# Layer 0's down projection moved to seven-product form for one more chunk, with the modulation-column work spread anew over the chunks and a new ordering edge on its VectorE reduction

A Trainium2 kernel in Tile, reviewed for correctness before it was run.

## The reference

~~~python
import math
import jax, jax.numpy as jnp
from jax import lax
import numpy as np
D_MODEL = 1024
BATCH = 1
SEQ = 512
DEPTH = 2
HEAD_DIM = 64
HEADS_A = 8
VDIM_A = 2 * HEAD_DIM
WIDTH_A = HEADS_A * VDIM_A
DILATED_GROUPS = ((128, 1), (512, 4), (2048, 16))
N_GROUPS_B = 3
HEADS_PER_GROUP_B = 4
HEADS_B = N_GROUPS_B * HEADS_PER_GROUP_B
WIDTH_B = HEADS_PER_GROUP_B * HEAD_DIM
D_FF = 4 * D_MODEL
ROPE_THETA = 500000.0
ROT_FRACTION = 4
Q_BLOCK = 128
EPS = 1e-6
NEG_INF = -1e30
Q_A_COLS = HEADS_A * 2 * HEAD_DIM
K_A_COLS = HEADS_A * 2 * HEAD_DIM
V_A_COLS = HEADS_A * VDIM_A
QKV_B_COLS = HEADS_B * HEAD_DIM
GATE_COLS = 2 * D_MODEL
IN_COLS = Q_A_COLS + K_A_COLS + V_A_COLS + 3 * QKV_B_COLS + GATE_COLS
IN_SPLITS = (
    Q_A_COLS,
    Q_A_COLS + K_A_COLS,
    Q_A_COLS + K_A_COLS + V_A_COLS,
    Q_A_COLS + K_A_COLS + V_A_COLS + QKV_B_COLS,
    Q_A_COLS + K_A_COLS + V_A_COLS + 2 * QKV_B_COLS,
    Q_A_COLS + K_A_COLS + V_A_COLS + 3 * QKV_B_COLS,
)
kernel_name = "hybrid_diffattn_dilated_encoder"
def rms_norm(x, g):
    xf = x.astype(jnp.float32)
    y = xf * lax.rsqrt(jnp.mean(xf * xf, axis=-1, keepdims=True) + EPS)
    return (y * g.astype(jnp.float32)).astype(x.dtype)
def rope_tables(positions):
    rot = HEAD_DIM // ROT_FRACTION
    inv_freq = ROPE_THETA ** (-jnp.arange(0, rot, 2, dtype=jnp.float32) / rot)
    ang = positions.astype(jnp.float32)[..., None] * inv_freq
    return jnp.cos(ang), jnp.sin(ang)
def apply_rope(x, cos, sin):
    half = cos.shape[-1]
    bshape = cos.shape[:2] + (1,) * (x.ndim - 3) + (half,)
    cs = cos.reshape(bshape).astype(x.dtype)
    sn = sin.reshape(bshape).astype(x.dtype)
    x1, x2, rest = x[..., :half], x[..., half:2 * half], x[..., 2 * half:]
    return jnp.concatenate([x1 * cs - x2 * sn, x2 * cs + x1 * sn, rest], axis=-1)
def diff_attention(q, k, v, lam):
    b, s, h, _, dh = q.shape
    nq = s // Q_BLOCK
    scale = dh ** -0.5
    qb = q.reshape(b, nq, Q_BLOCK, h, 2, dh).transpose(1, 0, 3, 4, 2, 5)
    kt = k.transpose(0, 2, 3, 1, 4)
    vt = v.transpose(0, 2, 1, 3)
    def block(qblk):
        sc = jnp.einsum('bhcqd,bhckd->bhcqk', qblk, kt).astype(jnp.float32) * scale
        p = jax.nn.softmax(sc, axis=-1)
        w = p[:, :, 0] - lam * p[:, :, 1]
        return jnp.einsum('bhqk,bhkd->bhqd', w.astype(vt.dtype), vt)
    o = lax.map(block, qb)
    return o.transpose(1, 0, 3, 2, 4).reshape(b, s, h, 2 * dh)
def dilated_window_attention(q, k, v, dilation, side):
    b, s, h, dh = q.shape
    L = s // dilation
    nb = -(-L // side)
    Lp = nb * side
    def split(t):
        return t.reshape(b, L, dilation, h, dh).transpose(0, 2, 3, 1, 4)
    qs = jnp.pad(split(q), ((0, 0),) * 3 + ((0, Lp - L), (0, 0)))
    pad_kv = ((0, 0),) * 3 + ((side, Lp - L + side), (0, 0))
    kp = jnp.pad(split(k), pad_kv)
    vp = jnp.pad(split(v), pad_kv)
    def band(t):
        return jnp.concatenate(
            [t[..., j * side:j * side + Lp, :].reshape(b, dilation, h, nb, side, dh) for j in range(3)],
            axis=-2)
    kb, vb = band(kp), band(vp)
    qb = qs.reshape(b, dilation, h, nb, side, dh)
    sc = jnp.einsum('bghnqd,bghnkd->bghnqk', qb, kb).astype(jnp.float32) * (dh ** -0.5)
    blk = jnp.arange(nb)[:, None, None]
    qpos = blk * side + jnp.arange(side)[None, :, None]
    kpos = blk * side - side + jnp.arange(3 * side)[None, None, :]
    valid = (jnp.abs(qpos - kpos) <= side) & (kpos >= 0) & (kpos < L)
    sc = jnp.where(valid, sc, NEG_INF)
    lse = jax.nn.logsumexp(sc, axis=-1)
    p = jnp.exp(sc - lse[..., None])
    o = jnp.einsum('bghnqk,bghnkd->bghnqd', p.astype(v.dtype), vb)
    o = o.reshape(b, dilation, h, Lp, dh)[..., :L, :].transpose(0, 3, 1, 2, 4).reshape(b, s, h, dh)
    lse = lse.reshape(b, dilation, h, Lp)[..., :L].transpose(0, 3, 1, 2).reshape(b, s, h)
    return o, lse
def setup_inputs(seed: int = 0) -> dict:
    key = jax.random.key(seed)
    ks = jax.random.split(key, 20)
    D = D_MODEL
    nrm = lambda k, shape, s: jax.random.normal(k, shape, jnp.float32) * s
    x = nrm(ks[0], (BATCH, SEQ, D), 1.0)
    c = nrm(ks[1], (BATCH, D), 1.0)
    offsets = jax.random.randint(ks[2], (BATCH, 1), 0, 1024, dtype=jnp.int32)
    positions = (jnp.arange(SEQ, dtype=jnp.int32)[None, :] + offsets).astype(jnp.int32)
    return {
        "x": x,
        "c": c,
        "positions": positions,
        "ada_w": nrm(ks[3], (DEPTH, D, 6 * D), D ** -0.5),
        "ada_b": nrm(ks[4], (DEPTH, 6 * D), 0.02),
        "norm_mix_g": 1.0 + nrm(ks[5], (DEPTH, D), 0.02),
        "norm_mlp_g": 1.0 + nrm(ks[6], (DEPTH, D), 0.02),
        "w_in": nrm(ks[7], (DEPTH, D, IN_COLS), D ** -0.5),
        "qk_gain_a": 1.0 + nrm(ks[8], (DEPTH, 2, HEAD_DIM), 0.02),
        "lambda_a": nrm(ks[9], (DEPTH, 4, HEAD_DIM), 0.1),
        "subln_g_a": 1.0 + nrm(ks[10], (DEPTH, VDIM_A), 0.02),
        "qk_gain_b": 1.0 + nrm(ks[11], (DEPTH, 2, HEAD_DIM), 0.02),
        "w_branch_a": nrm(ks[12], (DEPTH, WIDTH_A, D), WIDTH_A ** -0.5),
        "w_branch_b": nrm(ks[13], (DEPTH, WIDTH_B, D), WIDTH_B ** -0.5),
        "gate_bias": nrm(ks[14], (DEPTH, GATE_COLS), 0.02),
        "w_out": nrm(ks[15], (DEPTH, D, D), D ** -0.5),
        "w_mlp_up": nrm(ks[16], (DEPTH, D, D_FF), D ** -0.5),
        "w_mlp_down": nrm(ks[17], (DEPTH, D_FF, D), D_FF ** -0.5),
    }
def reference(x, c, positions, ada_w, ada_b, norm_mix_g, norm_mlp_g, w_in, qk_gain_a,
              lambda_a, subln_g_a, qk_gain_b, w_branch_a, w_branch_b, gate_bias, w_out,
              w_mlp_up, w_mlp_down):
    b, s, _ = x.shape
    cos, sin = rope_tables(positions)
    cond = jax.nn.silu(c)
    for l in range(DEPTH):
        mod = (cond @ ada_w[l] + ada_b[l])[:, None, :]
        shift_m, scale_m, gate_m, shift_f, scale_f, gate_f = jnp.split(mod, 6, axis=-1)
        h = rms_norm(x, norm_mix_g[l]) * (1.0 + scale_m) + shift_m
        proj = h @ w_in[l]
        qa, ka, va, qb, kb, vb, gates = jnp.split(proj, IN_SPLITS, axis=-1)
        qa = apply_rope(rms_norm(qa.reshape(b, s, HEADS_A, 2, HEAD_DIM), qk_gain_a[l, 0]), cos, sin)
        ka = apply_rope(rms_norm(ka.reshape(b, s, HEADS_A, 2, HEAD_DIM), qk_gain_a[l, 1]), cos, sin)
        va = va.reshape(b, s, HEADS_A, VDIM_A)
        lam_init = 0.8 - 0.6 * math.exp(-0.3 * l)
        lv = lambda_a[l].astype(jnp.float32)
        lam = jnp.exp(jnp.sum(lv[0] * lv[1])) - jnp.exp(jnp.sum(lv[2] * lv[3])) + lam_init
        oa = diff_attention(qa, ka, va, lam)
        oa = (rms_norm(oa, subln_g_a[l]) * (1.0 - lam_init)).reshape(b, s, WIDTH_A)
        qb = apply_rope(rms_norm(qb.reshape(b, s, N_GROUPS_B, HEADS_PER_GROUP_B, HEAD_DIM), qk_gain_b[l, 0]), cos, sin)
        kb = apply_rope(rms_norm(kb.reshape(b, s, N_GROUPS_B, HEADS_PER_GROUP_B, HEAD_DIM), qk_gain_b[l, 1]), cos, sin)
        vb = vb.reshape(b, s, N_GROUPS_B, HEADS_PER_GROUP_B, HEAD_DIM)
        outs, lses = [], []
        for g, (window, dilation) in enumerate(DILATED_GROUPS):
            o_g, lse_g = dilated_window_attention(qb[:, :, g], kb[:, :, g], vb[:, :, g],
                                                  dilation, window // (2 * dilation))
            outs.append(o_g)
            lses.append(lse_g)
        wgt = jax.nn.softmax(jnp.stack(lses, axis=0), axis=0)
        ob = jnp.sum(wgt[..., None].astype(x.dtype) * jnp.stack(outs, axis=0), axis=0)
        ob = ob.reshape(b, s, WIDTH_B)
        g_a, g_b = jnp.split(jax.nn.sigmoid(gates + gate_bias[l]), 2, axis=-1)
        y = (g_a * (oa @ w_branch_a[l]) + g_b * (ob @ w_branch_b[l])) @ w_out[l]
        x = x + gate_m * y
        h = rms_norm(x, norm_mlp_g[l]) * (1.0 + scale_f) + shift_f
        x = x + gate_f * (jnp.square(jax.nn.relu(h @ w_mlp_up[l])) @ w_mlp_down[l])
    return x
_drawn_inputs = setup_inputs
def setup_inputs(seed=0):
    import zlib
    import numpy as np
    out = dict(_drawn_inputs(seed))
    spreads = {}
    factors = {'norm_mix_g': 8.0,
     'norm_mlp_g': 2.74,
     'qk_gain_a': 8.0,
     'lambda_a': 8.0,
     'subln_g_a': 8.0,
     'qk_gain_b': 8.0,
     'gate_bias': 8.0}
    for name, (base, spread) in spreads.items():
        noise = np.random.default_rng([zlib.crc32(name.encode()), seed]).standard_normal(out[name].shape)
        drawn = base * np.exp(spread * noise) if base else spread * noise
        out[name] = __import__('jax').numpy.asarray(drawn.astype(out[name].dtype))
    for name, factor in factors.items():
        out[name] = (out[name] * factor).astype(out[name].dtype)
    return out
~~~

## The kernel before

This version passed the check below.

Parts that the change does not touch are left out, as marked.

~~~python
import math
from contextlib import ExitStack
import numpy as np
import concourse.bass as bass
import concourse.tile as tile
from concourse import mybir
from concourse._compat import with_exitstack
F32 = mybir.dt.float32
R32 = mybir.dt.float32r
BF = mybir.dt.bfloat16
I32 = mybir.dt.int32
AF = mybir.ActivationFunctionType
OP = mybir.AluOpType
AX = mybir.AxisListType
DEPTH = 2
D = 1024
NT = 4
KT = 8
HEADS = 8
NFF = 32
FCH = 4
EPS = 1e-6
NEG = -1e30
ROT = 16
THETA = 500000.0
NB_Q = 14
# ... lines 27 to 33 left out
def trunk(ctx, tc, x, c, pos, cols, rows, ada_w, w_qkv, w_gate, w_ba, w_bb, w_out, w_up, w_down, out):
    nc = tc.nc
    pool = lambda name, bufs=1, space=bass.MemoryType.SB: ctx.enter_context(
        tc.tile_pool(name=name, bufs=bufs, space=space))
    PS = bass.MemoryType.PSUM
# ... lines 39 to 52 left out
    def nosync(after, before):
        tc.add_manual_dep(after.ins, before.ins.name,
                          mybir.DependencyInfo(mybir.DependencyClass.NoSync,
                                               mybir.DependencyReason.DATA), reason="order")
    small = lambda shape, name: smallp.tile(shape, F32, name=name, tag="s")
    ordered = {"on": False}
    floor = [None]
    class Ordered:
        def __init__(self, eng):
            self.eng, self.last = eng, None
        def __getattr__(self, name):
            f = getattr(self.eng, name)
            def call(*a, **k):
                ins = f(*a, **k)
                if ordered["on"] and self.last is not None:
                    nosync(ins, self.last)
                self.last = ins
                return ins
            return call
    T_, V_, S_, G_ = Ordered(nc.tensor), Ordered(nc.vector), Ordered(nc.scalar), Ordered(nc.gpsimd)
    E_ = Ordered(nc.sync)
    matmul = T_.matmul
    transpose = T_.transpose
    big = lambda shape, dt, name: bigp.tile(shape, dt, name=name, tag="big")
    turns = [0]
    def acc(wide=True):
        turns[0] += 1
        if wide and turns[0] % 5 >= 2:
            return ssp.tile([128, 512], F32, name="acc", tag="s")
        return accp.tile([128, 512], F32, name="acc", tag="acc")
    tps = lambda: tpp.tile([128, 4, 128], F32, name="tp", tag="tp")
    cbc = consts.tile([128, D], F32, name="cbc")
    crow = rawp.tile([128, D], F32, name="crow", tag="raw")[0:1]
    E_.dma_start(crow, c)
    post = consts.tile([128, NT], I32, name="post")
    nc.scalar.dma_start(post, pos)
    colt = consts.tile([128, DEPTH, 81], F32, name="colt")
    nc.scalar.dma_start(colt, cols)
    gains = consts.tile([128, DEPTH, 2, 2, 64], F32, name="gains")
    adab = [colt[:, l, 0:48] for l in range(DEPTH)]
    gnorm = {(l, m): colt[:, l, 48 + 8 * m:56 + 8 * m] for l in range(DEPTH) for m in range(2)}
    gb = [colt[:, l, 64:80] for l in range(DEPTH)]
    modT = [consts.tile([128, 48], F32, name=f"modT{l}") for l in range(DEPTH)]
    sg = consts.tile([128, DEPTH], F32, name="sg")
    nlam = consts.tile([128, DEPTH], F32, name="nlam")
    ii = sp.tile([128, 128], F32, name="ii", tag="y")
    G_.iota(ii, pattern=[[-1, 128]], base=0, channel_multiplier=1, allow_small_or_imprecise_dtypes=True)
    identr = consts.tile([128, 128], R32, name="identr")
    V_.tensor_scalar(identr, ii, 0.0, None, op0=OP.is_equal)
    ident = identr.bitcast(F32)
    ones = sp.tile([1, 128], F32, name="ones", tag="y")
    V_.memset(ones, 1.0)
    half_neg = consts.tile([128, 8], F32, name="half_neg")
    V_.memset(half_neg, -0.5)
    sqs = [consts.tile([128, 4, 65], F32, name=f"sq{i}") for i in range(2)]
    for sq in sqs:
        V_.memset(sq[:, :, 64:65], EPS)
    sqn = [0]
    xr = {}
    def load_x(t, src):
        xt = big([128, D], F32, "xt")
        E_.dma_start(xt, src[t])
        return xt
    def ada(l, j, far=False, pool_=False, aside=False):
        if aside:
            raw = pp.tile([128, D], F32, name="raw", tag="p")
        else:
            raw = big([128, D], F32, "raw") if far else rawp.tile([128, D], F32, name="raw", tag="raw")
        E_.dma_start(raw, ada_w[l, j])
        m, bias = modT[l][:, j:j + 1], adab[l][:, j:j + 1]
        def add():
            S_.activation(raw, raw, AF.Copy, accum_out=m)
            V_.tensor_add(m, m, bias)
        if pool_:
            G_.tensor_mul(raw, raw, cbc)
            return add
        else:
            ins = V_.tensor_tensor_reduce(raw, raw, cbc, 1.0, bias, OP.mult, OP.add, m)
            if floor[0] is not None:
                nosync(ins, floor[0])
    lam_init = [0.8 - 0.6 * math.exp(-0.3 * l) for l in range(DEPTH)]
    def lambdas():
        lamt = sp.tile([128, DEPTH, 2, 2, 64], F32, name="lamt", tag="f512", bufs=6)
        E_.dma_start(lamt, bass.AP(tensor=rows.tensor, offset=rows.offset + 512, ap=[[0, 128], [1, 512]]))
        for l in range(DEPTH):
            d2 = small([128, 2], "d2")
            lj = sp.tile([128, 2, 64], F32, name="lj", tag="y")
            V_.tensor_mul(lj, lamt[:, l, :, 0], lamt[:, l, :, 1])
            V_.reduce_sum(d2, lj, axis=AX.X)
            e2 = small([128, 2], "e2")
            S_.activation(e2, d2, AF.Exp)
            V_.tensor_sub(nlam[:, l:l + 1], e2[:, 1:2], e2[:, 0:1])
            V_.tensor_scalar(nlam[:, l:l + 1], nlam[:, l:l + 1], -lam_init[l], None, op0=OP.add)
            V_.tensor_scalar(sg[:, l:l + 1], colt[:, l, 80:81], 1.0 - lam_init[l], None, op0=OP.mult)
    magic = 1.5 * 2.0 ** 23
    sn = consts.tile([128, NT, 8], F32, name="sn")
    cs = consts.tile([128, NT, 8], F32, name="cs")
    nsn = consts.tile([128, NT, 8], F32, name="nsn")
    def angles():
        posf = small([128, NT], "posf")
        V_.tensor_copy(posf, post)
        inv_freq = (THETA ** (-np.arange(0, ROT, 2) / ROT)).astype(np.float32)
        kt4 = sp.tile([128, 4, NT, 8], F32, name="kt4", tag="y")
        kk, ka, kb, ang = (kt4[:, i] for i in range(4))
        for i in range(8):
            V_.tensor_scalar(ang[:, :, i], posf, float(inv_freq[i]), None, op0=OP.mult)
        V_.tensor_scalar(kk, ang, 1.0 / (2.0 * math.pi), magic, op0=OP.mult, op1=OP.add)
        V_.tensor_scalar(kk, kk, -magic, None, op0=OP.add)
        V_.tensor_scalar(ka, kk, 1.0 / 2048.0, magic, op0=OP.mult, op1=OP.add)
        V_.tensor_scalar(ka, ka, -magic, 2048.0, op0=OP.add, op1=OP.mult)
        V_.tensor_sub(kb, kk, ka)
        for cp in _pi_parts():
            for kx in (ka, kb):
                V_.scalar_tensor_tensor(ang, kx, -float(cp), ang, op0=OP.mult, op1=OP.add)
        lim = 3.1415925
        V_.tensor_scalar(ang, ang, lim, -lim, op0=OP.min, op1=OP.max)
        V_.scalar_tensor_tensor(kk, ang, -1.0, ang, op0=OP.mult, op1=OP.min)
        V_.tensor_scalar(kk, kk, math.pi / 2.0, None, op0=OP.add)
        def sines():
            S_.activation(sn, ang, AF.Sin)
            S_.activation(cs, kk, AF.Sin)
            V_.tensor_scalar(nsn, sn, -1.0, None, op0=OP.mult)
        return sines
    GT = consts.tile([128, NT, 4, 64], F32, name="GT")
    ST = consts.tile([128, NT, 2, 4, 16], F32, name="ST")
    def tables(l):
        g = gains[:, l]
        G_.tensor_scalar(g[:, :, 0], g[:, :, 0], 0.125, None, op0=OP.mult)
        g4 = g.rearrange("p a b d -> p (a b) d")
        G_.tensor_copy(GT, g4[:, None].to_broadcast([128, NT, 4, 64]))
        for hf in range(2):
            G_.tensor_mul(
                GT[:, :, :, 8 * hf:8 * hf + 8],
                g4[:, None, :, 8 * hf:8 * hf + 8].to_broadcast([128, NT, 4, 8]),
                cs[:, :, None].to_broadcast([128, NT, 4, 8]))
            for ab in range(2):
                for qk in range(2):
                    G_.tensor_mul(
                        ST[:, :, ab, 2 * qk:2 * qk + 2, 8 * hf:8 * hf + 8],
                        g[:, ab, qk, 8 - 8 * hf:16 - 8 * hf][:, None, None].to_broadcast([128, NT, 2, 8]),
                        (nsn, sn)[hf][:, :, None].to_broadcast([128, NT, 2, 8]))
    mask0 = consts.tile([128, 7, 128], BF, name="mask0")
    mask12 = consts.tile([128, 2, 128], BF, name="mask12")
    def masks():
        ii = sp.tile([128, 128], F32, name="ii", tag="y")
        G_.iota(ii, pattern=[[-1, 128]], base=0, channel_multiplier=1, allow_small_or_imprecise_dtypes=True)
        mf = pp.tile([128, 7, 128], F32, name="mf", tag="p")
        G_.iota(mf, pattern=[[-1, 7], [-4, 128]], base=3, channel_multiplier=4,
# ... lines 201 to 210 left out
    def split_w(src, n=1024, scale=None, eng=None, spare=False):
        raw = rawp.tile([128, 1024], F32, name="raw", tag="raw")
# ... lines 213 to 215 left out
        else:
            hi, lo = (wp.tile([128, 1024], R32, name=n_, tag=n_) for n_ in ("wh", "wl"))
        if scale is None:
            S_.activation(hi[:, :n], raw[:, :n], AF.Copy)
            (eng or V_).tensor_sub(lo[:, :n], raw[:, :n], hi[:, :n].bitcast(F32))
        else:
            S_.activation(hi[:, :n], raw[:, :n], AF.Copy, scale=scale)
            V_.scalar_tensor_tensor(lo[:, :n], raw[:, :n], scale, hi[:, :n].bitcast(F32),
# ... lines 224 to 232 left out
    def square(xt, ms, hf):
        junk = sp.tile([128, 512], BF, name="junk", tag="f512", bufs=6)
        S_.activation(junk, xt[:, 512 * hf:512 * hf + 512], AF.Square, scale=1.0 / 32.0, accum_out=ms[:, hf:hf + 1])
    def norm(l, m, t, xt, ms, aT, pairs):
# ... lines 237 to 244 left out
        def turn(qs=range(2)):
# ... lines 246 to 248 left out
            for q in qs:
# ... lines 250 to 252 left out
                h32 = sp.tile([128, 4, 128], F32, name="h32", tag="f512", bufs=6)
# ... lines 254 to 262 left out
    def order(on):
        ordered["on"] = on
        if on:
            for e in (T_, V_, S_, G_, E_):
                e.last = None
        else:
            floor[0] = V_.last
    def affine(l, m):
        aT = small([128, KT], "aT")
# ... lines 272 to 274 left out
    def grow(l, m):
        g = pp.tile([128, D], F32, name="grow", tag="p")
        before = T_.last
        for q in range(2):
            tp = tps()
            for k in range(4):
                j = 24 * m + 16 + 4 * q + k
                ins = transpose(tp[:, k], modT[l][:, j:j + 1].to_broadcast([128, 128]), ident)
                if before is not None:
                    nosync(ins, before)
            S_.activation(g[:, 512 * q:512 * q + 512], tp.rearrange("p a b -> p (a b)"), AF.Copy)
        return g
    def qkv(l, p, ab, hT):
        w, kv, sts = [], [], []
        def outer(kt):
            if kt == 0:
                begin()
                for t in range(NT):
                    pool_, tag = ((ssp, "s"), (ssp, "s"), (ssp, "s"), (pvp, "pv"))[t]
                    sts[t]["ps"] = pool_.tile([128, 512], F32, name="acc", tag=tag)
# ... lines 295 to 302 left out
        def begin():
            kv.extend([big([128, 2, 512], R32, "q2"), big([128, 2, 512], R32, "k2"),
                       big([128, 2, 512], R32, "kl"),
                       halfp.tile([128, NT, 128], F32, name="v", tag="half")])
            G_.memset(kv[2][64:128, 0].bitcast(F32), 0.0)
            G_.memset(kv[2][0:64, 1].bitcast(F32), 0.0)
        def slot(t):
# ... lines 310 to 312 left out
            def part(k0, k1, f=None):
# ... lines 314 to 317 left out
                for kt in range(k0, k1):
                    wh, wl = w[kt // 2]
                    cw = slice(384 * (kt % 2), 384 * (kt % 2) + 384)
                    mm3(st["ps"][:, :384], hT[kt][0][:, tk], hT[kt][1][:, tk], wh[:, cw], wl[:, cw],
                        kt == 0, kt == KT - 1)
                if k1 == KT and f is not None:
                    f(st["ps"][:, 384:512])
            def post1():
# ... lines 326 to 335 left out
                y = st["y"] = sp.tile([128, 4, 64], F32, name="y", tag="y")
# ... lines 337 to 339 left out
                sw = sp.tile([128, 4, 2, 8], F32, name="sw")
# ... lines 341 to 344 left out
            def post2():
                y = st["y"]
                T = sp.tile([128, 12, 64], R32, name="T", tag="T", bufs=3)
# ... lines 348 to 354 left out
            def turn():
                q2, k2, kl, _ = kv
                T = st["T"]
# ... lines 358 to 382 left out
    def att_a(l, kv, oaT):
        st = {}
        def begin():
            st["pv"] = pvp.tile([128, NT, 128], F32, name="pv", tag="pv")
            st["r"] = small([128, NT, 2], "r0")
        def tile_(t):
            u = {}
            qt = slice(128 * t, 128 * t + 128)
            def score():
# ... lines 392 to 394 left out
                p = u["p"] = pp.tile([128, 2, 512], F32, name="p", tag="p")
                sm = u["sm"] = small([128, 2], "sm")
                ss = [ssp.tile([128, 512], F32, name="s", tag="s") for _ in range(2)]
# ... lines 398 to 408 left out
            def turn():
# ... lines 410 to 412 left out
                u["wT"] = sp.tile([128, 4, 128], F32, name="wT", tag="f512", bufs=6)
# ... lines 414 to 417 left out
            def leave():
                pv = st["pv"]
                if t == 0:
                    st["so"] = small([128, NT], "so")
                    st["o"] = sp.tile([128, NT, 128], F32, name="o", tag="f512", bufs=6)
# ... lines 423 to 428 left out
            return {"score": (0, score), "mix": (0, mix), "turn": (2, turn), "value": (2, value),
                    "leave": (3, leave)} | ({"out": (4, lambda: to_T(st["o"], oaT))} if t == NT - 1 else {})
        def after():
            r0, so, o = st["r"][:, :, 0], st["so"], st["o"]
# ... lines 433 to 438 left out
    def att_b(kvs, obT):
        st = {}
        def begin():
            st["pv"] = pvp.tile([128, NT, 2, 64], F32, name="pvb", tag="pv")
            st["sum"] = small([128, NT, 2], "sall")
        def tile_(t, hd):
            u = {}
            qt = slice(128 * t, 128 * t + 128)
            hc = slice(64 * hd, 64 * hd + 64)
            def score():
                if t == 0 and hd == 0:
                    begin()
                s0 = ssp.tile([128, 512], F32, name="s0", tag="s")
                s1 = ssp.tile([128, 512], F32, name="s1", tag="s")
                scores(s0, hd, qt, kvs[0], slice(0, 512))
                for g in (1, 2):
                    scores(s1[:, 128 * g - 128:128 * g], hd, qt, kvs[g], qt)
                e = u["e"] = pp.tile([128, 6, 128], F32, name="e", tag="p")
                n1 = small([128, 1], "n1")
                n2 = small([128, 1], "n2")
                V_.tensor_tensor_reduce(
                    e[:, 0:4].rearrange("p a b -> p (a b)"), s0,
                    mask0[:, 3 - t:7 - t].rearrange("p a b -> p (a b)"),
                    -1.0, 1e38, OP.add, OP.min, n1)
                V_.tensor_tensor_reduce(
                    e[:, 4:6].rearrange("p a b -> p (a b)"), s1[:, 0:256],
                    mask12.rearrange("p a b -> p (a b)"), -1.0, n1, OP.add, OP.min, n2)
                last_exp[0] = S_.activation(e, e, AF.Exp, bias=n2, scale=-1.0,
                                                   accum_out=st["sum"][:, t, hd:hd + 1])
            def turn():
                u["wT"] = []
                for a, n in ((0, 4), (4, 2)):
                    tp = tps()
                    for k in range(n):
                        transpose(tp[:, k], u["e"][:, a + k], ident)
                    wt = sp.tile([128, 4, 128], F32, name="wT", tag="f512", bufs=6)
                    S_.activation(wt[:, :n], tp[:, :n], AF.Copy)
                    u["wT"].append(wt)
            def value():
                pv = st["pv"]
                for k in range(4):
                    matmul(pv[:, t, hd], u["wT"][0][:, k], kvs[0][3][:, k, hc], start=k == 0, stop=False)
                for g in (1, 2):
                    matmul(pv[:, t, hd], u["wT"][1][:, g - 1], kvs[g][3][:, t, hc],
                           start=False, stop=g == 2)
            return {"score": (0, score), "turn": (1, turn), "value": (1, value)} | (
                {"leave": (2, after), "out": (3, lambda: to_T(st["o"], obT))}
                if t == NT - 1 and hd == 1 else {})
        def after():
            rb = small([128, NT, 2], "rb")
            V_.reciprocal(rb, st["sum"])
            o = st["o"] = sp.tile([128, NT, 128], F32, name="ob", tag="f512", bufs=6)
            V_.tensor_mul(o.rearrange("p t (a d) -> p t a d", a=2), st["pv"],
                                 rb[:, :, :, None].to_broadcast([128, NT, 2, 64]))
        return [tile_(t, hd) for t in range(NT) for hd in range(2)]
    def proj_T(w, kts, srcT, o=None):
        ps = acc() if o is None else o
        for i, kt in enumerate(kts):
            wh, wl, c0 = w[i]
            cw = slice(c0, c0 + 128)
            mm3(ps, wh[:, cw], wl[:, cw], srcT[kt][:, 0], srcT[kt][:, 1], i == 0, i == len(kts) - 1)
        return ps
    HI = V_
    NRAW = 3
    SPILL = 2
    POOLED = (2, 5)
    spilled = dram.tile([KT, 2, 128, 512], F32, name="spilled")
    EARLY = 3
    LAG = 2
    STRIDE = 2
    WIDE = ([*range(18, 25)], [*range(13), *range(18, 25)])
    POST = 90
    TURN = 18
    FIRST = 0
    AHEAD = 4
    SEVEN = (6, 7)
    def halves(hT):
        pairs = [[big([128, 2, 512], R32, "hT") for _ in range(2)] for _ in range(KT // 2)]
        hT.extend((pairs[kt // 2][0][:, kt % 2], pairs[kt // 2][1][:, kt % 2]) for kt in range(KT))
        return pairs
    def prepare(l):
        hT = []
        return hT, [qkv(l, p, int(p < 6), hT) for p in range(NB_Q)]
    def first_norm():
        nT = [big([128, 2, 512], F32, "nT") for _ in range(4)]
        rs, ns = {}, {}
        def scale(t):
            ms = small([128, 2], "ms")
            rs[t] = small([128, 1], "rs")
            if t < 2:
                for hf in range(2):
                    square(xr[t], ms, hf)
                rsq(rs[t], ms)
            else:
                junk = pp.tile([128, D], F32, name="junk", tag="p")
                V_.tensor_tensor_reduce(junk, xr[t], xr[t], 1.0 / D, EPS, OP.mult, OP.add, ms[:, 0:1])
                G_.tensor_tensor(rs[t], ms[:, 0:1], half_neg[:, :1], op=OP.pow)
        def scaled(t):
            ns[t] = pp.tile([128, D], F32, name="n", tag="p")
            V_.tensor_scalar(ns[t], xr[t], rs[t], None, op0=OP.mult)
        def turn(t):
            for q in range(2):
                tp = tps()
                for k in range(4):
                    transpose(tp[:, k], ns[t][:, (4 * q + k) * 128:(4 * q + k + 1) * 128], ident)
                for i in range(2):
                    S_.activation(nT[2 * q + i][:, :, 128 * t:128 * t + 128], tp[:, 2 * i:2 * i + 2], AF.Copy)
        return nT, scale, scaled, turn
    def first_products(nT, turn, hT, pieces, gslots):
        aT = small([128, KT], "aT")
        gdone = [0] * len(gslots)
        def scales(kt):
            ada(0, 8 + kt, True)
        def rest(kt):
            add = ada(0, kt, True, kt in POOLED)
            if kt % 2 == 0:
                pieces[0]["load"](kt // 2)
            if add is not None:
                add()
        scales(0)
        rest(0)
        turn(3)
        for kt in range(KT):
            V_.scalar_tensor_tensor(aT[:, kt:kt + 1], modT[0][:, 8 + kt:9 + kt], 1.0,
                                    gnorm[0, 0][:, kt:kt + 1], op0=OP.add, op1=OP.mult)
            h32 = sp.tile([128, 512], F32, name="h32", tag="f512", bufs=6)
            S_.activation(h32, nT[kt // 2][:, kt % 2], AF.Identity, scale=aT[:, kt:kt + 1],
                          bias=modT[0][:, kt:kt + 1])
            S_.activation(hT[kt][0], h32, AF.Copy)
            if kt + 1 < KT:
                scales(kt + 1)
            V_.tensor_sub(hT[kt][1], h32, hT[kt][0].bitcast(F32))
            if kt < len(gslots):
                gslots[kt]["load"](True)
            if kt + 1 < KT:
                rest(kt + 1)
            if kt > 5:
                pieces[1]["load"](2 * kt - 12)
                pieces[1]["load"](2 * kt - 11)
            pieces[0]["outer"](kt)
            for i in range(min(kt + 1, len(gslots))):
                gslots[i]["outer"](gdone[i], kt + 1)
                gdone[i] = kt + 1
        lambdas()
# ... lines 583 to 610 left out
    for l in range(DEPTH):
        if l == 0:
            hT, pieces = prepare(0)
            halves(hT)
        else:
            hT, pieces = nxt
        if l == 0:
            xsrc = x
        else:
            xsrc = x2d
        gates = {}
        def gate_slot(j, i):
# ... lines 623 to 625 left out
            def outer(k0, k1):
                if k0 == 0:
                    pool_, tag = ((tpp, "tp"), (accp, "acc"))[i]
                    st["ps"] = pool_.tile([128, 512], F32, name="acc", tag=tag)
# ... lines 630 to 633 left out
            def spill():
                raw = sp.tile([128, 512], F32, name="graw", tag="f512", bufs=6)
                S_.activation(raw, st["ps"], AF.Copy)
                E_.dma_start(spilled[j, i], raw)
            def fetch():
                if i == 0:
                    gates[j] = [halfp.tile([128, 512], F32, name="gate", tag="half") for _ in range(2)]
# ... lines 641 to 643 left out
            def part(k0, k1):
                if k0 == 0:
                    if i == 0:
                        gates[j] = [halfp.tile([128, 512], F32, name="gate", tag="half") for _ in range(2)]
                    if "w" not in st:
                        load()
                    st["ps"] = acc(j >= NRAW)
# ... lines 651 to 662 left out
            def sigmoid():
                ins = S_.activation(gates[j][i], st["src"], AF.Sigmoid,
                                           bias=gb[l][:, 8 * i + j:8 * i + j + 1])
                nosync(ins, last_exp[0])
            return {"parts": [lambda f: part(0, 3), lambda f: part(3, 6), lambda f: part(6, 8)],
                    "sigmoid": sigmoid, "load": load, "outer": outer, "spill": spill, "fetch": fetch}
# ... lines 669 to 700 left out
        MODS = len(mods)
        post1_at, post2_at, turn_at = {}, {}, {}
        for k in range(nq):
            at = k + 1 if k >= done else STRIDE * k + done + FIRST
            post1_at.setdefault((at, k < done), []).append(slots[k])
            post2_at.setdefault((at + (k < done), k < done), []).append(slots[k])
            if k < TURN:
                turn_at.setdefault((at + 2 + (k < done), False), []).append(slots[k])
            else:
                turn_at.setdefault((at + 1, True), []).append(slots[k])
        for k in range(done, max(len(slots), max(x[0] for x in due) + 1)):
# ... lines 712 to 718 left out
            if l > 0 and k in early:
                early[k]()
            parts = slots[k]["parts"] if k < len(slots) else [lambda f: None] * 3
            for sl in turn_at.get((k, False), []):
                sl["turn"]()
                sl["kl"]((sl if sl in slots[:done] else slots[k - 1])["bank"]()[:, 384:512])
            for sl in post2_at.get((k, True), []):
                sl["post2"]()
# ... lines 727 to 742 left out
            load(2)
            parts[2](due_t[0]["kl"] if due_t and k < nq else None)
            if k >= nq:
                for sl in due_t:
# ... lines 747 to 762 left out
        for j in range(KT):
            for jj in range(NRAW if j == 0 else j + AHEAD, min(j + 1 + AHEAD, KT)):
                for i in range(2):
                    if l == 0 and (jj, i) in spill_slots:
# ... lines 767 to 778 left out
            za = sp.tile([128, 512], F32, name="za", tag="f512", bufs=6)
            zb = sp.tile([128, 512], F32, name="zb", tag="f512", bufs=6)
# ... lines 781 to 794 left out
        for cc in range(2):
# ... lines 796 to 801 left out
            for t in range(NT):
# ... lines 803 to 810 left out
                d = sp.tile([128, 512], F32, name="d", tag="f512", bufs=6)
                V_.tensor_mul(d, ps, gm[:, cs_])
                V_.tensor_add(x1[t][:, cs_], x1[t][:, cs_], d)
                if cc == 0:
                    ms[t] = msp.tile([128, 2], F32, name="ms2", tag="ms")
                    square(x1[t], ms[t], 0)
                else:
                    norms.append(norm(l, 1, t, x1[t], ms[t], aT, pF))
                    if t > 0:
# ... lines 820 to 824 left out
                    if t > 0:
                        up[t - 1] = [split_w(w_up[l, t - 1])]
        seven = lambda fc: fc < SEVEN[l]
        def up_part(j, lo, hi):
            if j not in up:
                up[j] = [split_w(w_up[l, j])]
            if lo == 0:
                up[j].append(acc() if j < EARLY else ubank())
            (wh, wl), ps = up[j]
            hs = slice(lo, hi)
# ... lines 835 to 843 left out
        if l + 1 < DEPTH:
            x2d = dram.tile([NT, 128, D], F32, name=f"x2d{l}")
        upturn = [0]
        def ubank():
            upturn[0] += 1
            pool_, tag = ((ssp, "s"), (pvp, "pv"))[upturn[0] % 2]
            return pool_.tile([128, 512], F32, name="acc", tag=tag)
        def dbank():
            upturn[0] += 1
            pool_, tag = ((ssp, "s"), (tpp, "tp"), (tpp, "tp"))[upturn[0] % 3]
            return pool_.tile([128, 512], F32, name="acc", tag=tag)
        def product(banks, u, w, start):
            wh, wl = w
            for i, ps in enumerate(banks):
                for k in range(2):
                    tk = slice(256 * k + 128 * i, 256 * k + 128 * i + 128)
                    cw = slice(512 * k, 512 * k + 512)
                    mm3(ps, u[:, 0, tk], u[:, 1, tk], wh[:, cw], wl[:, cw], start and k == 0, k == 1,
                        skip_group_check=not start)
        ys, qs, uT, zb = {}, {}, [], []
        FC = NFF // FCH
        def ups(fc, fs):
            if fs[0] == 0:
                uT.clear()
            for f in fs:
                j = fc * FCH + f
                ps = up_part(j, 256, 512) if j < EARLY else up_part(j, 0, 512)
                r = sp.tile([128, 512], F32, name="r", tag="f512", bufs=6)
                S_.activation(r, ps, AF.Relu)
# ... lines 873 to 876 left out
                else:
                    q = sp.tile([128, 512], F32, name="q", tag="f512", bufs=6)
# ... lines 879 to 883 left out
        def rowside(fc):
# ... lines 885 to 887 left out
            s1, s2, s3, s4 = (sp.tile([128, 2, 256], F32, name="s7", tag="f512", bufs=6) for _ in range(4))
# ... lines 889 to 904 left out
            u[3] = usplit(s4)
            u[4] = usplit(a22)
            return u
        def columnside(fc):
            r11, r12, t1, t2 = (big([128, 1024], F32, "raw") for _ in range(4))
            r21, r22 = (rawp.tile([128, 1024], F32, name="raw", tag="raw") for _ in range(2))
            for r, (j, k) in ((r11, (0, 0)), (r12, (0, 1)), (r22, (1, 1)), (r21, (1, 0))):
                E_.dma_start(r, w_down[l, fc, k, j])
            V_.tensor_sub(t1, r12, r11)
            V_.tensor_sub(t2, r22, t1)
            V_.tensor_sub(r12, r22, r12)
            return r11, r21, t2, t1, r12, r22
        def gated(i, cc):
            xs = slice(512 * cc, 512 * cc + 512)
            for k, y in enumerate(ys.pop((i, cc))):
                t = 2 * i + k
                V_.tensor_mul(y, y, gf[:, xs])
                V_.tensor_add(x1[t][:, xs], x1[t][:, xs], y)
        def down7(fc, u, b, rest):
            def spare():
                if rest:
                    rest.pop(0)()
            def wsplit(raw):
                hi, lo = (wp.tile([128, 1024], R32, name=n_, tag=n_) for n_ in ("wh", "wl"))
                S_.activation(hi, raw, AF.Copy)
                V_.tensor_sub(lo, raw, hi.bitcast(F32))
                return hi, lo
            r11, r21, t2, t1, t3, r22 = b
            def take(y, ps):
                if y not in ys:
                    ys[y] = [halfp.tile([128, 512], F32, name="y7", tag="half") for _ in range(2)]
                    for yt, b in zip(ys[y], ps):
                        S_.activation(yt, b, AF.Copy)
                else:
                    for yt, b in zip(ys[y], ps):
                        V_.tensor_add(yt, yt, b)
            bank = lambda pool_, tag: [pool_.tile([128, 512], F32, name="acc", tag=tag) for _ in range(2)]
            xb, yb = bank(ssp, "s"), bank(tpp, "tp")
            if not zb:
                zb.extend(bank(accp, "acc"))
            product(xb, u[1], wsplit(r11), True)
            take((0, 0), xb)
            if fc == FC - 2:
                gated(0, 0)
            spare()
            w21 = wsplit(r21)
            V_.tensor_sub(r21, r21, t2)
            product(zb, u[2], w21, fc == 0)
            product(xb, u[6], wsplit(t2), False)
            take((0, 1), xb)
            spare()
            product(yb, u[5], wsplit(t1), True)
            take((1, 1), yb)
            spare()
            product(xb, u[7], wsplit(t3), False)
            take((1, 1), xb)
            if fc == FC - 2:
                gated(1, 1)
            spare()
            product(yb, u[3], wsplit(r22), False)
            take((0, 1), yb)
            spare()
            product(xb, u[4], wsplit(r21), False)
            take((1, 0), xb)
        todo = [lambda i=i: ada(l, i, aside=True) for i in range(40, 48)]
        counts = [1, 2, 2, 1, 1, 1]
        if l + 1 < DEPTH:
            todo += [lambda i=i: ada(l + 1, i, aside=True) for i in range(24)]
            counts = [0, 4, 5, 5, 5, 5, 8]
        fill = {l: {fc: [todo.pop(0) for _ in range(n)] for fc, n in enumerate(counts)}}
        for fc in range(FC):
            last = fc == FC - 1
            if seven(fc):
                w7 = columnside(fc)
            ups(fc, (2, 3) if fc and seven(fc - 1) else range(FCH))
            if fc == FC - 2:
                gf = grow(l, 1)
            if seven(fc):
                u7 = rowside(fc)
                ups(fc + 1, (0, 1))
                down7(fc, u7, w7, fill[l].pop(fc, []))
                continue
            extra = fill[l].pop(fc, [])
            if last and l + 1 < DEPTH:
                nxt = prepare(l + 1)
                for i in range(2):
                    nxt[1][0]["load"](i, True)
            for cc in range(2):
                w = [split_w(w_down[l, fc, cc, i]) for i in range(2)]
                if last and l + 1 < DEPTH and cc == 0:
                    nxt[1][0]["load"](2)
                ahead = last and cc == 1 and l + 1 < DEPTH
                if ahead:
                    pairs = halves(nxt[0])
                    aT = affine(l + 1, 0)
                    norms = []
                    order(True)
                    nxt[1][0]["load"](3)
                for t in range(NT):
                    tk = slice(128 * t, 128 * t + 128)
                    final = last and l == DEPTH - 1 and cc == 1 and t == NT - 1
                    y = ys.get((t // 2, cc))
                    if last:
                        d = sp.tile([128, 512], F32, name="d", tag="f512", bufs=6)
                        if y is not None:
                            gated(t // 2, cc)
                    held = cc == 0 and t < 2
                    for lo, hi in ((0, 256), (256, 512)) if final else ((0, 512),):
                        ps = zb[t] if held else (acc() if last and cc else dbank())[:, lo:hi]
                        for f in range(FCH):
                            wh, wl = w[f // 2]
                            cw = slice(512 * (f % 2) + lo, 512 * (f % 2) + hi)
                            mm3(ps, uT[f][:, 0, tk], uT[f][:, 1, tk], wh[:, cw], wl[:, cw], f == 0 and not held,
                                f == FCH - 1, skip_group_check=held)
                        if not last:
                            if not held:
                                V_.tensor_add(y[t % 2], y[t % 2], ps)
                            if t % 2:
                                gated(t // 2, cc)
                            if extra:
                                extra.pop(0)()
                            continue
                        xs = slice(512 * cc + lo, 512 * cc + hi)
                        V_.tensor_mul(d[:, lo:hi], ps, gf[:, xs])
                        V_.tensor_add(x1[t][:, xs], x1[t][:, xs], d[:, lo:hi])
                        if last and l == DEPTH - 1:
                            E_.dma_start(out[t, :, xs], x1[t][:, xs])
                    if last and l + 1 < DEPTH and cc == 0:
                        ms[t] = msp.tile([128, 2], F32, name="ms2", tag="ms")
                        square(x1[t], ms[t], 0)
                    if ahead:
                        norms.append(norm(l + 1, 0, t, x1[t], ms[t], aT, pairs))
                        if t > 1:
                            norms[t - 2][2]([0])
                        norms[t][0]()
                        E_.dma_start(x2d[t], x1[t])
                        if t > 0:
# ... lines 1042 to 1047 left out
_ORDER = ["x", "c", "pos", "cols", "rows", "ada_w", "w_qkv", "w_gate", "w_ba", "w_bb", "w_out", "w_up",
          "w_down"]
def _layout(i):
    C = np.ascontiguousarray
# ... lines 1052 to 1088 left out
def kernel(**inputs):
# ... lines 1090 to 1094 left out
    for name in _ORDER:
        arrays[f"in_{name}"] = a[name]
        args.append(nc.dram_tensor(f"in_{name}", a[name].shape, mybir.dt.from_np(a[name].dtype),
                                   kind="ExternalInput").ap())
    args.append(nc.dram_tensor("out_x", (NT, 128, D), F32, kind="ExternalOutput").ap())
# ... lines 1100 to 1105 left out
~~~

## The change

The MLP down projection handles most of its eight chunks with a seven-product (Strassen-Winograd) scheme instead of eight products. The change lets layer 0 use that scheme for chunks 0 to 6, as layer 1 already does. The 32 modulation columns computed in the shadow of this phase are redistributed over chunks 1 to 6. Each such column's VectorE reduction is also ordered behind the VectorE instruction issued just before it, so that it runs where the code places it.

~~~diff
--- before.py
+++ after.py
@@ -126,11 +126,12 @@
         if pool_:
             G_.tensor_mul(raw, raw, cbc)
             return add
         else:
+            before = V_.last if aside else floor[0]
             ins = V_.tensor_tensor_reduce(raw, raw, cbc, 1.0, bias, OP.mult, OP.add, m)
-            if floor[0] is not None:
-                nosync(ins, floor[0])
+            if before is not None:
+                nosync(ins, before)
     lam_init = [0.8 - 0.6 * math.exp(-0.3 * l) for l in range(DEPTH)]
     def lambdas():
         lamt = sp.tile([128, DEPTH, 2, 2, 64], F32, name="lamt", tag="f512", bufs=6)
         E_.dma_start(lamt, bass.AP(tensor=rows.tensor, offset=rows.offset + 512, ap=[[0, 128], [1, 512]]))
@@ -510,9 +511,9 @@
     POST = 90
     TURN = 18
     FIRST = 0
     AHEAD = 4
-    SEVEN = (6, 7)
+    SEVEN = (7, 7)
     def halves(hT):
         pairs = [[big([128, 2, 512], R32, "hT") for _ in range(2)] for _ in range(KT // 2)]
         hT.extend((pairs[kt // 2][0][:, kt % 2], pairs[kt // 2][1][:, kt % 2]) for kt in range(KT))
         return pairs
@@ -969,9 +970,9 @@
         todo = [lambda i=i: ada(l, i, aside=True) for i in range(40, 48)]
         counts = [1, 2, 2, 1, 1, 1]
         if l + 1 < DEPTH:
             todo += [lambda i=i: ada(l + 1, i, aside=True) for i in range(24)]
-            counts = [0, 4, 5, 5, 5, 5, 8]
+            counts = [0, 5, 5, 5, 6, 6, 5]
         fill = {l: {fc: [todo.pop(0) for _ in range(n)] for fc, n in enumerate(counts)}}
         for fc in range(FC):
             last = fc == FC - 1
             if seven(fc):
~~~

## The check

The check is the build for the chip, then a run in the instruction-level simulator with its race detector on. The run must end, and the outputs must be finite and agree with the reference within bounds. The ways it can end:

A. it passes
B. a data race: two accesses to the same memory (SBUF, PSUM or DRAM) that nothing orders, a PSUM bank conflict among them
C. a semaphore race: a wait that different increments can meet, or an increment or clear that is not ordered with a wait and can change what the wait sees
D. deadlock or hang: instructions wait on each other for ever, whether the build finds the cycle, the simulator stops, or the run times out
E. NaN or inf turns up in an output or on the way
F. wrong values: finite, but they differ from the reference by more than the check allows
G. a read of memory that was never written or still holds another tile's data, or an access out of bounds
H. the build refuses the kernel: no space, an operand or instruction that the hardware rules do not allow, or a check of the builder such as low-precision accumulation
I. the chip stops the program with an error

## The review, before the run

**Modulation columns against the places that run them (least trusted).** For `l == 0`, `todo` holds `ada(0, 40..47)` at indices 0–7 and `ada(1, 0..23)` at indices 8–31. The new `counts = [0, 5, 5, 5, 6, 6, 5]` sums to 32, so every closure is dealt into `fill`.

A seven-product chunk runs its closures only through `spare()`, which pops one entry per call. `down7` is shown in full and calls `spare()` five times: after the first `take((0, 0), xb)`, after the first `take((0, 1), xb)`, after `take((1, 1), yb)`, after the second `(1, 1)` take, and after `take((0, 1), yb)`. None follows `take((1, 0), xb)`, and nothing drains `rest`. The list is passed as `fill[l].pop(fc, [])` and then `continue` drops it.

The old counts gave at most 5 to chunks 0–5. Their 8 at chunk 6 matched the plain loop's 2 × 4 trips of `extra.pop(0)()`. The new counts give 6 to chunks 4 and 5, so one closure is lost in each:
- Chunk 4 gets indices 15–20. Index 20, `ada(1, 12)`, never runs.
- Chunk 5 gets indices 21–26. Index 26, `ada(1, 18)`, never runs.

Chunk 6 gets 27–31, five entries, and all run.

**What reads the missing columns.** `modT[1]` is its own `consts` tile, and no visible line clears it or fills these two columns elsewhere. Column 12 is the attention-norm scale for feature block 4. `affine(l + 1, 0)` in chunk 7 needs scale columns 8–15, so `aT[:, 4]` is built from bytes never written.

The simulator holds NaN there. The NaN scales block 4 of the normed input on every token. Every QKV and gate product contracts over all eight blocks, so layer 1 becomes NaN throughout and reaches `out`. Column 18 is read later by `grow(1, 0)` as part of the attention gate. The build has little to object to, because the tile has other writers and the shapes are unchanged. The remaining doubt is whether the tool reports the NaN or the unwritten read itself.

**Own-layer gate columns.** `ada(0, 40..47)` are indices 0–7, finished by chunk 2. `grow(0, 1)` reads them at chunk 6. Safe.

**Seven products at chunk 6.** `ups(7, (0, 1))` runs before `down7(6)`, and chunk 7 then takes `(2, 3)` because `seven(6)` holds. `rowside(6)` consumes `qs`, not `uT`, so `uT.clear()` takes nothing from it. Safe.

**Accumulators.** `gated(0, 0)` and `gated(1, 1)` pop their pairs at chunk 6. In chunk 7, `ys.get` returns None for them and `gated` handles `(1, 0)` and `(0, 1)` once each. `gf` exists before `down7(6)`. Layer 1 already follows this path.

**PSUM.** `zb` opens with `fc == 0` and afterwards accumulates with start false through chunk 7's held tiles. Its two banks stay apart from `xb` on tag `s` and `yb` on tag `tp`. `grow` takes its `tp` tiles after chunk 5's last `take` from `yb`. Safe.

**SBUF slots.** Layer 0 now runs `columnside(6)` before `halves(nxt[0])`. Its four `big` tiles have their last readers in `down7(6)`, which precedes the new `hT` writes, so later tiles wait on earlier work. `raw` for the aside columns still uses tag `p`. No cycle found.

**Ordering edge.** `before = V_.last if aside else floor[0]` is taken before the reduction is issued, so the edge always points to earlier code on the same engine and a None is skipped. It is a NoSync edge and removes no data dependency. Safe.

**Numerics.** Layer 1 already passes with seven chunks. One more chunk in layer 0 adds little rounding.

Chances: A 0.03, B 0.01, C 0.00, D 0.02, E 0.62, F 0.03, G 0.27, H 0.02, I 0.00.

Forecast: E.

## The result

The version read memory that it had not written, or went out of bounds.

~~~text
RuntimeError: Attempt to read data for sbuf tensor modT1_105 (id: 12) accessed memory that's partially uninitialized
~~~

## The repair

A later version passed the same check. Against the failing version:

~~~diff
--- before.py
+++ after.py
@@ -961,18 +961,20 @@
             take((1, 1), xb)
             if fc == FC - 2:
                 gated(1, 1)
             spare()
             product(yb, u[3], wsplit(r22), False)
             take((0, 1), yb)
             spare()
             product(xb, u[4], wsplit(r21), False)
             take((1, 0), xb)
+            while rest:
+                spare()
         todo = [lambda i=i: ada(l, i, aside=True) for i in range(40, 48)]
         counts = [1, 2, 2, 1, 1, 1]
         if l + 1 < DEPTH:
             todo += [lambda i=i: ada(l + 1, i, aside=True) for i in range(24)]
             counts = [0, 5, 5, 5, 6, 6, 5]
         fill = {l: {fc: [todo.pop(0) for _ in range(n)] for fc, n in enumerate(counts)}}
         for fc in range(FC):
             last = fc == FC - 1
             if seven(fc):
~~~

## Why

The fault is a mismatch between how many closures are dealt to a chunk and how many that chunk can run. The change sets `counts = [0, 5, 5, 5, 6, 6, 5]` for layer 0, and a seven-product chunk hands its share to `down7(fc, u7, w7, fill[l].pop(fc, []))`. Inside `down7` the only consumer is `spare()`, which does `rest.pop(0)()` once per call. It is called five times. Nothing else drains `rest`, and `continue` then discards the list.

The list `todo` has 32 entries in layer 0. Indices 0–7 are `ada(0, 40)` to `ada(0, 47)`, and index i from 8 on is `ada(1, i - 8)`. The chunks receive:
- chunk 1: indices 0–4
- chunk 2: indices 5–9
- chunk 3: indices 10–14
- chunk 4: indices 15–20
- chunk 5: indices 21–26
- chunk 6: indices 27–31

Chunks 4 and 5 hold six each. Index 20, which is `ada(1, 12)`, and index 26, which is `ada(1, 18)`, are never called. `ada` is the visible writer of `modT[l][:, j:j + 1]`, so columns 12 and 18 of `modT1` stay unwritten.

The earlier counts `[0, 4, 5, 5, 5, 5, 8]` fitted. Chunks 1 to 5 had at most five, and chunk 6 still took the plain loop, whose two `cc` passes of four `t` trips pop up to eight.

The message names `modT1` and calls the memory "partially uninitialized". That fits a read covering several columns of which one is missing. In code order, `affine(l + 1, 0)` in chunk 7 comes before layer 1's own work. The layer-0 code shows columns 8–15 to be the scales for the attention norm (`modT[0][:, 8 + kt:9 + kt]`), so column 12 lies among those that `affine` needs. The body of `affine` is left out, and the message names no instruction, so this reader is an inference. Column 18 belongs to the range 16–23 that `grow` reads for m = 0. The run stopped with one error, so whether that read would have been reported next is not run.

The repair adds two lines at the end of `down7`:

`while rest:`
`spare()`

Every closure left over now runs after `take((1, 0), xb)` of its own chunk. The sixth entry of chunk 4 writes column 12 and the sixth of chunk 5 writes column 18, both before chunk 7. The loop ends because each call pops one entry. This cures the fault, since the missing values are now computed and no filler is written in their place.

The repair leaves `counts`, `SEVEN = (7, 7)` and the new `before = V_.last if aside else floor[0]` edge as they were, and that version passes. The seventh chunk and the ordering edge are therefore not the cause. A counts-only repair is also conceivable: seven chunks of five calls offer 35 places for 32 closures, for example `[2, 5, 5, 5, 5, 5, 5]`. That is not run.

## On a chip

It would do harm on a chip too: nothing shown computes columns 12 and 18, so layer 1 would take one block's norm scale and one block's attention gate from whatever bytes SBUF held. This rests on the code and the reference. What those bytes would be, and how large the error, nothing shown tells.

## The review in hindsight

The review found the cause before the run. The deciding step was to count the `spare()` calls in `down7`, set five against the sixes in `counts`, and carry the indices through to `ada(1, 12)` and `ada(1, 18)`. Its forecast letter was wrong: it chose E, with G at 0.27.

The step that went astray comes after "The simulator holds NaN there." From there the review followed the value through the norm and the products to `out`, as if the first event were a NaN in the results. It noted that "The remaining doubt is whether the tool reports the NaN or the unwritten read itself", but gave the larger chance to the later event. Its own sentence, "`aT[:, 4]` is built from bytes never written", already described case G. That read comes before any NaN can reach an output, and the question was how the kernel fails first.

## What to carry to other kernels

When work is dealt out as a list of closures, compare each share with the number of places that pop from it on the path that chunk takes, and check that something drains the remainder. A total that adds up, here 32, does not show that each part is run. When a change moves a chunk to another path, or rewrites the shares, recount both sides. When the result is a column nobody writes, the run above shows that the checker can stop at the read itself, before any NaN shows in an output.
